# A change to a kernel

A Trainium2 kernel in raw Bass. Each change is traced through the code before it is run; then its result is given, and at the end why.

## The inputs

From the reference program:

~~~python
D_MODEL = 1024
BATCH = 1
SEQ = 1024
DEPTH = 1
D_MIX = D_MODEL
D_SGU = D_MIX // 2
SGU_GROUPS = 4
SGU_GROUP_DIM = D_SGU // SGU_GROUPS
CHUNK = 128
N_HEADS = 8
HEAD_DIM = (D_MIX - D_SGU) // N_HEADS
N_KV_HEADS = 2
GQA_GROUP = N_HEADS // N_KV_HEADS
ROT_DIM = HEAD_DIM // 4
ROPE_THETA = 500000.0
IDX_HEADS = 8
IDX_DIM = 64
TOPK_MAX = 256
Q_BLOCK = 128
D_FF = 4 * D_MODEL
EPS = 1e-6
COL_SIZES = (D_SGU, D_SGU,
             N_HEADS * HEAD_DIM,
             N_KV_HEADS * HEAD_DIM,
             N_KV_HEADS * HEAD_DIM,
             IDX_HEADS * IDX_DIM,
             IDX_DIM,
             IDX_HEADS)
D_IN = sum(COL_SIZES)
_first_inputs = first_inputs
_narrow_inputs = first_inputs
RWKV_WIDTH = D_MODEL // 2
RWKV_HEAD = 64
RWKV_HEADS = RWKV_WIDTH // RWKV_HEAD
DECAY_LORA = 64
AAA_LORA = 64
GATE_LORA = 128
LNX_EPS = 64e-5
DECAY_SCALE = math.exp(-0.5)
SSM_WIDTH = D_MODEL // 2
SSM_GROUP = 16
SSM_GROUPS = SSM_WIDTH // SSM_GROUP
SSM_STATE = 64
def setup_inputs(seed=0):
    out = dict(first_inputs(seed))
    for name, value in second_inputs(seed + 1).items():
        if name != "x":
            out[name + "_2"] = value
    return out
def setup_inputs(seed=0):
    import zlib
    import numpy as np
    out = dict(_drawn_inputs(seed))
    spreads = {}
    factors = {}
    for name, (base, spread) in spreads.items():
        noise = np.random.default_rng([zlib.crc32(name.encode()), seed]).standard_normal(out[name].shape)
        drawn = base * np.exp(spread * noise) if base else spread * noise
        out[name] = __import__('jax').numpy.asarray(drawn.astype(out[name].dtype))
    for name, factor in factors.items():
        out[name] = (out[name] * factor).astype(out[name].dtype)
    return out
~~~

## The kernel

This version passes the check below. Parts that the changes do not touch are left out, as marked.

~~~python
from contextlib import ExitStack, nullcontext
import numpy as np
import concourse.bass as bass
from concourse import mybir
P = 128
S = 1024
D = 1024
HALF = 512
KT = D // P
NT = S // P
D_SGU = 512
HEADS = 8
# ... lines 13 to 15 left out
FT = D_FF // P
# ... lines 17 to 19 left out
SHIFT_TILES = 14
# ... lines 21 to 37 left out
COLS = [
# ... lines 39 to 61 left out
        self.sem = nc.alloc_semaphore(name) if ctx is None else ctx.enter_context(nc.semaphore(name))
        self.n = 0
    def at(self, count):
        return self.n + count
class Share:
    def __init__(self, of, base, every=1):
        self.sem, self.of, self.base, self.every = of.sem, of, base, every
    def at(self, count):
        return self.of.n + self.base + self.every * count
# ... lines 71 to 75 left out
        self.psum = ctx.enter_context(nc.psum_tensor("psum", [P, 8, HALF], F32))
        self.ring = self.sbuf(ctx, "weight_ring", [P, RING, KT * P])
        self.cols = self.sbuf(ctx, "cols", [P, N_COLS])
# ... lines 79 to 82 left out
        self.slab_loaded = [self.flag(f"slab_loaded_{i}") for i in range(RING)]
        self.slab_used = self.flag("slab_used")
        self.slab_high = self.flag("slab_high")
        self.slab_split = self.flag("slab_split")
        self.tile_high = self.flag("tile_high")
        self.tile_split = self.flag("tile_split")
        self.part_free = self.flag("part_free")
        self.acc_free = self.flag("acc_free")
# ... lines 91 to 125 left out
    def stay_busy(self, pe, bank, times):
        for _ in range(times):
            pe.matmul(self.psum[:, bank, 0:P], self.const("ident"), self.const("ident"), start=True, stop=True)
# ... lines 129 to 133 left out
        at = COL_AT[name][0] + t
        return self.cols[:, at:at + n]
    def const(self, name):
        at, n = CONST_AT[name]
# ... lines 138 to 145 left out
    def wait(self, n=None):
        self.eng.wait_ge(self.of.sem, self.n if n is None else n)
# ... lines 148 to 151 left out
    sem, value = chain
# ... lines 153 to 164 left out
    weights, cols = after
# ... lines 166 to 169 left out
def rms_norm(nc, K, ctx, src, tiles, out, gain, bias=None, add=None, size=None, eps="eps",
             side=None, store=None):
# ... lines 172 to 280 left out
    psum = K.psum
# ... lines 282 to 297 left out
        _, after = K.turn_of_ring()
        by_pe = [s for s in range(FIRST_BY_PE, LATER) if (s - FIRST_BY_PE) % 2 == 0 or s > FIRST_BY_PE + 2 * (ALTERNATE - 1)]
        by_dve = [s for s in range(LATER) if s not in by_pe]
        at = {}
# ... lines 302 to 311 left out
                sp.dma_start(K.cols[:], K.dram["cols"]).then_inc(K.setup.sem, 16)
# ... lines 313 to 448 left out
        for f, many in ((landed[0], 16), (landed[1], 16), (K.load_done, 16), (K.slab_used, len(by_pe)), (K.sq_ready, KT),
                        (K.sq_used, KT), (K.pe_done, 4), (K.act_done, 4), (K.root_ready, 2), (row_kept, 2),
                        (w_val_landed, 16), (slab_added, len(by_dve))):
# ... lines 452 to 473 left out
def rotate_and_score(nc, K, x, parts, rot, cos, sin, packed, partner, score, val, w_idx, w_val, bits):
    N = 10
    weights = [K.dram["w_rot"][t] for t in ROT_ORDER]
    high, low = parts
    psum = K.psum
    used0, loaded0 = K.slab_used.n + RING, [f.n for f in K.slab_loaded]
    ahead, after = K.turn_of_ring()
# ... lines 481 to 485 left out
    with ExitStack() as ctx:
        w_high = K.sbuf(ctx, "weight_high", [P, 2, KT * P], F32R)
        w_low = K.sbuf(ctx, "weight_low", [P, 2, KT * P], F32R)
# ... lines 489 to 494 left out
        high0, split0, tile0, xhigh0, kept0 = K.slab_high.n, K.slab_split.n, K.tile_split.n, K.tile_high.n, K.acc_free.n + 2
# ... lines 496 to 502 left out
        def wait_used(eng, t):
            eng.wait_ge(K.slab_used.sem, used0 + t + 1)
# ... lines 505 to 514 left out
        with nc.Block(no_gpsimd_drain=True) as block:
# ... lines 516 to 656 left out
            def _(dve):
# ... lines 658 to 714 left out
                for t in range(N):
                    many = 2 * pairs_by_tile[t]
# ... lines 717 to 733 left out
    for f, many in ((mod_added, LATER), (unpacked, 32 * (N - len(LAST_ROTATED))), (values_made, NT),
                    (values_copied, NT)) + tuple((f, 16 * FIRST_BY_RING // 4) for f in landed):
# ... lines 736 to 742 left out
def select_and_gate(nc, K, parts, merged, score, bits, rot, found, cos, sin, packed):
    high, low = parts
# ... lines 745 to 752 left out
    ahead, after = K.turn_of_ring()
    assert ahead
    with ExitStack() as ctx:
# ... lines 756 to 760 left out
        w_high = K.sbuf(ctx, "weight_high", [P, 2, KT * P], F32R)
        w_low = K.sbuf(ctx, "weight_low", [P, 2, KT * P], F32R)
# ... lines 763 to 791 left out
        with nc.Block(no_gpsimd_drain=True) as block:
# ... lines 793 to 815 left out
            def _(pe):
                def tokens(n, k, first, last):
                    slot, cols, at = k // 2, slice(k % 2 * D_SGU, (k % 2 + 1) * D_SGU), slice(n * P, (n + 1) * P)
# ... lines 819 to 897 left out
            def _(act):
# ... lines 899 to 937 left out
                SQUARES = {4: 0, 6: 1, 7: 2, 8: 3, 12: 4, 16: 5, 17: 6, 18: 7}
# ... lines 939 to 1151 left out
def attend(nc, K, rot, val, never, found, out, gated):
# ... lines 1153 to 1159 left out
    banks = [(i, half) for i, (b, _) in enumerate(steps) for half in range(1 if b < 4 else 2)]
# ... lines 1161 to 1176 left out
        low = K.sbuf(ctx, "minus_max", [P, 2, HEADS])
# ... lines 1178 to 1189 left out
        psum = K.psum
# ... lines 1191 to 1468 left out
def mix_and_ffn(nc, K, x_twin, room_twin, hid_twin, weights, x_from, w_up, w_down, gain, bias, first, x_dram, kept, out=None, shared_block=None):
    OUTS, MIX, PAIRS, STEPS = 4, 2 * KT, FT // 2, 56
    SLOTS, REC = 6, 7 * HALF
    x_kept, p1_kept_dram, hid_dram, s2_dram = kept
    ahead, after = K.turn_of_ring()
    assert ahead
    halves = (slice(0, HALF), slice(HALF, S))
    (x, x_operand), (room, room_operand), (hid_b, hid_operand) = x_twin, room_twin, hid_twin
    psum = K.psum
    ones = K.const("ones")
# ... lines 1479 to 1483 left out
    if first:
        SQUARES = [("joined", KT), ("DVE", KT), ("DVE", OUTS), ("DVE", OUTS), ("DVE", OUTS), ("PE", KT), ("DVE", OUTS - 1),
                   ("PE", 1), ("PE", KT)]
        X2_0, X2_1, Y_0A, Y_1A, Y_1B, X3_1, Y_0E, Y_0L, X3_0 = range(9)
    else:
        SQUARES = [("DVE", OUTS), ("DVE", OUTS), ("DVE", OUTS), ("DVE", 2), ("PE", OUTS - 2)]
        Y_0A, Y_1A, Y_1B, Y_0E, Y_0L = range(5)
    begin, takers, counts = [], [], {"PE": 0, "DVE": 0}
    for who, many in SQUARES:
# ... lines 1493 to 1516 left out
    w_landed, tiles_by, w_adds_by = [], [], []
# ... lines 1518 to 1522 left out
    with ExitStack() as ctx:
# ... lines 1524 to 1527 left out
        pair_high, pair_low = pairs_operand[:, 0:KT * HALF], pairs_operand[:, KT * HALF:2 * KT * HALF]
        source = [(pair_high, pair_low), (late_operand[:, 0:KT * HALF], late_operand[:, KT * HALF:2 * KT * HALF])]
        flat_x, flat_r = (at[:].rearrange("p t s -> p (t s)") for at in (x, room))
        flat_x_operand, flat_r_operand = (at[:].rearrange("p t s -> p (t s)") for at in (x_operand, room_operand))
# ... lines 1532 to 1539 left out
        root_o_down, root_x_down, acc_early = parts[:, 0:2 * HALF], parts[:, 2 * HALF:4 * HALF], parts[:, 4 * HALF:5 * HALF]
# ... lines 1541 to 1560 left out
        (w_rounded, w_split, pair_rounded, pair_split) = K.slab_high, K.slab_split, K.tile_high, K.tile_split
        rounded0, split0, load0 = pair_rounded.n + MIX, pair_split.n + MIX, K.load_done.n
# ... lines 1563 to 1569 left out
        later_x_stored = K.shared_flag("ffn_later_x_stored")
# ... lines 1571 to 1574 left out
        SLABS, OPERANDS = MIX + PAIRS + 1, MIX + KT
# ... lines 1576 to 1581 left out
        tile_ended = Share(product, len(order))
# ... lines 1583 to 1593 left out
        def wait(eng, of, count):
            eng.wait_ge(of.sem, of.at(count))
# ... lines 1596 to 1603 left out
        loaded_next = [at + sum(16 if n < MIX else 32 for n in range(slot, SLABS, RING)) for slot, at in enumerate(loaded0)]
# ... lines 1605 to 1608 left out
        def wait_used(eng, n):
            if n < MIX:
                eng.wait_ge(K.slab_used.sem, used0 + n + 1)
            elif n == MIX:
                wait_product(eng, "p1", 0)
            else:
                wait_product(eng, "p2", n - MIX - 1)
        def wait_taken(eng, j):
            who, count = takers[j]
            wait(eng, {"PE": sq_summed, "DVE": acc_added}[who], count)
        def sq_at(j):
            if first and j < begin[Y_0A]:
                return tiles(flat_r, 8 + j % 2)
            if first and begin[X3_1] <= j < begin[Y_0E]:
                return tiles(pairs, 8 + j - begin[X3_1])
            return sq_down[j % 4]
# ... lines 1625 to 1634 left out
        def w_high(n):
            return parts_operand[:, (n % 2) * KT * P:(n % 2 + 1) * KT * P]
        def w_low(n):
# ... lines 1638 to 1641 left out
        def residual(h, t):
            return x[:, t, halves[h]]
        NORMED, AHEAD = OPERANDS + 5 + STEPS, SLABS + 2 * PAIRS + STEPS
        def next_high(h, t):
            return x_operand[:, t, halves[h]]
# ... lines 1647 to 1655 stand in the diff
                def load(n):
                    slot = n % RING
                    wait(sp, w_split, n - RING + 1)
                    if n < MIX:
                        sp.dma_start(K.ring[:, slot, :], weights[n % KT]).then_inc(K.slab_loaded[slot].sem, 16)
                        return
                    m = n - MIX
                    sp.dma_start(K.ring[:, slot, 0:HALF], w_up[max(m - 1, 0)][:, HALF:2 * HALF]) \
                        .then_inc(K.slab_loaded[slot].sem, 16)
                    sp.dma_start(K.ring[:, slot, HALF:2 * HALF], w_up[min(m, PAIRS - 1)][:, 0:HALF]) \
                        .then_inc(K.slab_loaded[slot].sem, 16)
                def keep_x(h):
# ... lines 1668 to 1671 left out
                    sp.dma_start(x_kept[:, :, halves[h]], x[:, :, halves[h]]).then_inc(x_stored.sem, 16)
# ... lines 1673 to 1783 left out
                for n in range(STEPS):
# ... lines 1785 to 1790 left out
                    if 50 <= n < 50 + RING and after is not None:
                        slab, cols = n - 50, after[1]
# ... lines 1793 to 1815 left out
            def _(pe):
# ... lines 1817 to 1873 left out
                def sum_squares(bank, group, begins=True, idle=0):
                    many = SQUARES[group][1]
                    for i in range(many):
                        j = begin[group] + i
                        K.stay_busy(pe, 4, idle)
                        wait(pe, sq_made, j + 1)
                        sum_of(bank, sq_at(j), begins=begins and i == 0, ends=i == many - 1).then_inc(sq_summed.sem, 1)
# ... lines 1881 to 1886 left out
                def early(what, m):
# ... lines 1888 to 1905 left out
                def down(what, n, u):
                    whi, wlo, hhi, hlo = sets[n % 2]
                    last = steps[n + 1][0] != what if n + 1 < STEPS else True
                    if what == "p65":
                        for slot, base, opens in ((1, 0, False), (0, OUTS, u == 0)):
                            for t in range(OUTS):
                                if slot == 0 and u == 0:
                                    wait(pe, c_added, t + 1)
                                pass_over(psum[:, base + t, :], (whi, wlo), slot * HALF + t * P, (hhi, hlo), slot, opens,
                                          u == PAIRS - 1, slot == 1).then_inc(tile_ended.sem, 1)
# ... lines 1916 to 1918 left out
                    for t in range(OUTS):
# ... lines 1920 to 1928 left out
                        mm.then_inc(tile_ended.sem, 1)
# ... lines 1930 to 1938 left out
                for m in range(PAIRS + 1):
                    wait(pe, w_split, MIX + m + 1)
# ... lines 1941 to 1990 left out
                sum_of(6, acc_early, ends=False)
# ... lines 1992 to 1998 stand in the diff
                def square(j, of):
                    if taken_first(j) is not None:
                        wait_taken(act, taken_first(j))
                    act.activation(sq_at(j), of, ACT.Square).then_inc(sq_made.sem, 1)
# ... lines 2003 to 2005 left out
                def log_of(to, bank):
                    logs.append(to)
                    act.activation(to, psum[:, bank, :], ACT.Ln, scale=1.0 / D, bias=K.col("eps")).then_inc(log_made.sem, 1)
                def root_of(to):
                    wait(act, log_made, len(logs))
                    act.activation(to, to, ACT.Exp, scale=-0.5).then_inc(root_made.sem, 1)
# ... lines 2012 to 2017 stand in the diff
                def round_source(half, k):
                    act.activation(tiles(source[half][0], k), room[:, k, halves[half]], ACT.Copy).then_inc(pair_rounded.sem, 1)
                def round_w(n):
                    act.wait_ge(K.slab_loaded[n % RING].sem, landed(n))
                    wait(act, w_split, 2)
                    wait_used(act, n - 2)
                    act.activation(w_high(n), K.ring[:, n % RING, :], ACT.Copy).then_inc(w_rounded.sem, 1)
# ... lines 2025 to 2036 left out
                def square_first_x(t):
                    act.wait_ge(added.sem, added0 + t + 1)
                    act.activation(tiles(o, t), residual(0, t), ACT.Square).then_inc(sq_made.sem, 1)
# ... lines 2040 to 2050 left out
                def shift_h(half, k):
                    if half == 0:
                        act.wait_ge(pair_split.sem, split0 + k + 1)
# ... lines 2054 to 2244 left out
                for n in range(STEPS):
# ... lines 2246 to 2258 left out
                    if 43 <= n < 47:
# ... lines 2260 to 2264 left out
                        square(begin[Y_1A] + t, tiles(y22, t) if first else residual(1, OUTS + t))
                    if n == 49:
                        for t in range(OUTS):
                            wait(act, c_added, 2 * OUTS + t + 1)
                            square(begin[Y_1B] + t, tiles(y12, t) if first else residual(1, t))
                    if n == 50:
                        load_log_table(3)
                    if n == 51:
                        wait(act, summed, 4 if first else 3)
                        root(((root_o_down if first else root_x_down)[:, halves[1]], 4))
# ... lines 2275 to 2280 stand in the diff
                        square(begin[Y_0E] + t, psum[:, t, :])
                        if t == 2:
                            load_log_table(0)
                    wait(act, sq_summed, 2)
                    root((root_o_down[:, halves[0]], 6))
                    for t in range(KT):
                        square_x(X3_0, 0, t, 3 * KT + t + 1)
# ... lines 2288 to 2299 stand in the diff
                    for t in range(KT):
                        round_normed(0, t, KT + t)
                else:
                    for t in range(OUTS):
                        wait(act, c_added, 3 * OUTS + t + 1)
                        square(begin[Y_0E] + t, residual(0, OUTS + t))
                        if t == 1:
                            load_log_table(2)
                    wait(act, sq_summed, counts["PE"])
                    root((root_x_down[:, halves[0]], 6))
# ... lines 2310 to 2339 left out
            def _(dve):
                def rest(high, low, of):
                    return dve.tensor_tensor(out=low, in0=of, in1=plain(high), op=ALU.subtract)
                def split_w(n):
# ... lines 2344 to 2346 left out
                    dve.tensor_copy(w_high(n), K.ring[:, n % RING, :]).then_inc(w_rounded.sem, 1)
                    rest_of_w(n)
                def rest_of_w(n):
                    wait(dve, w_rounded, n + 1)
                    rest(w_high(n), w_low(n), K.ring[:, n % RING, :]).then_inc(w_split.sem, 1)
                def wait_root(count):
                    wait(dve, root_made, count)
# ... lines 2354 to 2368 left out
                def add_square(group, i, to, opens):
                    j = begin[group] + i
                    wait(dve, sq_made, j + 1)
                    if opens:
                        dve.tensor_copy(to, sq_at(j)).then_inc(acc_added.sem, 1)
# ... lines 2374 to 2495 left out
                def rest_of_down(n):
                    whi, wlo, hhi, hlo = sets[n % 2]
# ... lines 2498 to 2514 left out
                def add_second(h, t, count):
                    add_scaled(h, t, output_of(h, t), 40, count, tmp_down, root_o_down, ALU.add if t < OUTS else ALU.subtract)
# ... lines 2517 to 2636 left out
                for n in range(STEPS):
                    if n == 16:
                        for t in range(OUTS):
                            wait(dve, tile_ended, tiles_by[14] + t + 1)
# ... lines 2641 to 2653 left out
                    if n == 49:
                        for t in range(OUTS):
                            wait(dve, tile_ended, tiles_by[47] + t + 1)
# ... lines 2657 to 2684 left out
                    if first and n >= 51:
                        for t in {51: (0,), 52: (1, 2), 53: (3, 4), 54: (5, 6), 55: (7,)}[n]:
                            add_second(1, t, 2 * KT + t)
# ... lines 2688 to 2692 left out
                    if n + 2 < STEPS:
                        add_down_weights(n + 2)
                if first:
                    def normed(half, t):
                        dve.scalar_tensor_tensor(out=hid_b[:, 2 * t + half, :], in0=residual(half, t), scalar=out(t),
                                                 in1=root_x_down[:, halves[half]], op0=ALU.mult, op1=ALU.mult) \
                            .then_inc(h_made.sem, 1)
# ... lines 2700 to 2728 stand in the diff
                        add_output(residual(0, OUTS + t), residual(0, OUTS + t), t, ALU.subtract)
                        if 1 <= t <= 2:
                            add_square(Y_0E, t - 1, acc_early, False)
                    wait(dve, dw_split, STEPS)
# ... lines 2733 to 2739 stand in the diff
                    (w_added_up, 3 * PAIRS + w_adds_by[-1]), (seeded, PAIRS), (c_made, 2 * PAIRS + (3 if first else 4) * OUTS), (t_hid, 3 * PAIRS),
                    (early_added, 0 if first else 3 * OUTS),
                    (sq_made, len(takers)), (acc_added, counts["DVE"]), (sq_summed, counts["PE"]), (tmp_made, made[0]),
                    (summed, 4 if first else 3), (root_made, 8 if first else 4), (log_made, 8 if first else 4),
                    (added, 4 * KT if first else MIX), (stored, 16 * KT if first else 0),
                    (later_x_stored, 16 if first else 0),
# ... lines 2746 to 2748 left out
        f.n += many
    for n in range(SLABS):
        K.slab_loaded[n % RING].n += 16 if n < MIX else 32
    for b, f in enumerate(p1_stored):
# ... lines 2753 to 2771 left out
def shift_and_features(nc, K, h, parts, parts_dram, decay_dram, gate_dram, mag, s5_dram, w_ahead, block):
    dram = K.dram
    high, low = parts
    gate, bonus = h[:, 0:WT, :], h[:, WT:2 * WT, :]
# ... lines 2776 to 2787 stand in the diff
    for j in range(WT):
        PE_EVENTS += [("rates", j, 0)] + ([("bonus", j - 1)] if j else []) + [("rates", j, 1), ("sums", j)]
# ... lines 2790 to 2803 left out
    with ExitStack() as ctx:
        def buf(name, shape):
            return K.sbuf(ctx, name, list(shape))
        w_high = K.sbuf(ctx, "weight_high", [P, 2, KT * P], F32R)
        w_low = K.sbuf(ctx, "weight_low", [P, 2, KT * P], F32R)
# ... lines 2809 to 2816 left out
        dt, are, small, em, theta, turns, cos, sin, half, t0, t1, nr, ar, ai, rden, cr, ci = (
            buf(n, (P, M)) for n in (
                "dt", "are", "dt_are", "expm1", "theta", "theta_turns", "cos_theta", "sin_theta", "sin_half", "s5_t0",
                "s5_t1", "nr", "abar_re", "abar_im", "rden", "coef_re", "coef_im"))
# ... lines 2821 to 2851 left out
        early = [K.shared_flag(f"landed_{g}") for g in range(2)]
# ... lines 2853 to 2865 left out
        def at(g):
            return slice(g * HALF, (g + 1) * HALF)
        def rkv(j, g):
            base = 1 + 3 * (j % 2)
            return [zm[:, base + i, at(g)] for i in range(3)]
# ... lines 2871 to 2877 stand in the diff
            eng.wait_ge(K.posted.sem, mixed0 + n + 1)
        def steps_of(n):
            j, i = (n - 4) // 3, (n - 4) % 3
            return (j, i) if n >= 4 and j < WT else (None, None)
        with nullcontext():
            @block.vector
            def _(dve):
                c = Chain(dve, K.dve_done)
                def done(event, ins):
                    assert c.step(ins) == dve_at[event]
# ... lines 2888 to 2894 stand in the diff
                    t, to = SHIFT_ORDER[n], zm[:, room_of(n), 1:S]
                    dve.wait_ge(K.acc_free.sem, free0 + n + 1)
                    dve.scalar_tensor_tensor(out=to, in0=banks(n).rearrange("p b f -> p (b f)")[:, 0:S - 1],
                                             scalar=K.col("mu", t), in1=to, op0=ALU.mult, op1=ALU.add) \
                        .then_inc(K.posted.sem, 1)
                def rates_and_run(j, g):
                    k = rkv(j, g)[1]
                    wait_mixed(dve, 3 + 3 * j)
                    if j:
                        dve.wait_ge(early[g].sem, early0[g] + EARLY * j)
# ... lines 2905 to 2912 left out
                    done(("before", j, g), dve.tensor_tensor(out=tmp[:, g, :], in0=run[:, g, :], in1=rate[:, g, :],
                                                             op=ALU.subtract))
# ... lines 2915 to 3024 left out
                def inputs_to_state(o):
                    if o == 0:
                        for g in range(2):
                            dve.wait_ge(early[g].sem, early0[g] + EARLY * WT)
# ... lines 3029 to 3081 left out
                        dve.tensor_tensor(out=first, in0=first, in1=skip_at[rows].rearrange("p (s q) c -> p s q c", q=2), op=ALU.add).then_inc(skip_added.sem, 1)
                done("one_less", dve.tensor_scalar(one_less[:], K.col("mu", 0, SHIFT_TILES), -1.0, 1.0, op0=ALU.mult,
# ... lines 3084 to 3090 stand in the diff
                        guard(j, 0)
                        guard(j, 1)
                    if n < SHIFT_TILES:
# ... lines 3094 to 3132 left out
            def _(sp):
                def load(n):
                    sp.wait_ge(K.slab_split.sem, split0 + n - RING + 1)
# ... lines 3136 to 3138 left out
                def load_next(slot):
                    sp.wait_ge(K.slab_split.sem, split0 + N - RING + slot + 1)
# ... lines 3141 to 3192 left out
                for n in range(N):
# ... lines 3194 to 3205 left out
                    if n >= SHIFT_TILES:
                        t = n - SHIFT_TILES
                        sp.wait_ge(K.acc_free.sem, free0 + n + 1)
# ... lines 3209 to 3229 left out
                for g in range(2):
                    sp.wait_ge(early[g].sem, early0[g] + EARLY * WT)
# ... lines 3232 to 3234 left out
            @block.tensor
            def _(pe):
# ... lines 3237 to 3253 stand in the diff
                    cols = slice(k * P, (k + 1) * P)
                    whi, wlo = w_ahead[n]
                    for m, (w, x) in enumerate(((whi, high), (whi, low), (wlo, high))):
                        mm = pe.matmul(banks(n)[:, g, :], w[:, cols], x[:, k, at(g)],
                                       start=(k == 0 and m == 0), stop=(k == KT - 1 and m == 2))
                    if g == 0 and k == KT - 1:
                        mm.then_inc(K.slab_used.sem, 1)
                def first_two():
# ... lines 3262 to 3267 stand in the diff
                            if k:
                                part_of_half(1, g, k - 1)
# ... lines 3270 to 3274 left out
                def rates(j, g):
                    cols = slice(j * P, (j + 1) * P)
                    if j or g:
                        pe.wait_ge(act_sem, act_at["a", j - (g == 0), 1 - g])
                    pe.matmul(psum[:, 4, :], up[0:64, 0, cols], zm[0:64, 0, at(g)], start=True, stop=True)
# ... lines 3280 to 3315 left out
                for n in range(N):
# ... lines 3317 to 3321 left out
                    if n == 25:
                        lags()
# ... lines 3324 to 3329 stand in the diff
                                gate_lora(j, g)
                    j, i = (n - 3) // 3, (n - 3) % 3
# ... lines 3332 to 3341 left out
            def _(act):
# ... lines 3343 to 3345 left out
                def keep(n):
                    wait_used(act, n)
                    if n < SHIFT_TILES:
                        t = SHIFT_ORDER[n]
                        if n >= 8:
                            j = (n - 2) // 3 - 2
                            for g in range(2):
                                act.wait_ge(early[g].sem, early0[g] + EARLY * (j + 1))
                            act.wait_ge(dve_sem, dve_at["bonus", j, 1, 1])
                        act.activation(zm[:, room_of(n), :], banks(n), ACT.Identity, scale=one_less[:, t:t + 1]) \
                            .then_inc(K.acc_free.sem, 1)
                    else:
                        t = n - SHIFT_TILES
                        if t < 2:
                            for g in range(2):
                                act.wait_ge(early[g].sem, early0[g] + EARLY * (WT - 1))
# ... lines 3362 to 3364 left out
                        act.activation(stage(t), banks(n), ACT.Sigmoid).then_inc(K.acc_free.sem, 1)
# ... lines 3366 to 3374 left out
                def square(j, g):
                    act.wait_ge(dve_sem, dve_at["kk", j, g])
                    if j:
                        act.wait_ge(dve_sem, dve_at["beta_end", j - 1, g])
                        act.wait_ge(early[g].sem, early0[g] + EARLY * j)
                    done(("square", j, g), act.activation(norm[:, g, :], kk[:, g, :], ACT.Square))
                def exps(j, g):
                    act.wait_ge(dve_sem, dve_at["before", j, g])
# ... lines 3383 to 3412 left out
                for n in range(N):
# ... lines 3414 to 3417 left out
                    if n == 22:
                        for g in range(2):
                            act.wait_ge(early[g].sem, early0[g] + EARLY * WT)
# ... lines 3421 to 3435 left out
                    if n >= 3 and j < WT:
# ... lines 3437 to 3441 left out
                            square(j, 1)
                            exps(j, 0)
# ... lines 3444 to 3450 stand in the diff
                    (early[0], EARLY * WT), (early[1], EARLY * WT), (late[0], LATE * WT), (late[1], LATE * WT),
                    (gates_stored[0], 8 * GATE_TILES), (gates_stored[1], 8 * GATE_TILES)):
        f.n += many
    for n in range(N):
        K.slab_loaded[n % RING].n += 16
def split_proj(dve, K, n, w_parts):
    dve.wait_ge(K.slab_loaded[n].sem, K.slab_loaded[n].n + 16)
    split(dve, (K.slab_high.sem, K.slab_high.n + n + 1), K.ring[:, n, 0:WT * P], w_parts[:, proj_slot(n, 0), :],
          w_parts[:, proj_slot(n, 1), :]).then_inc(K.slab_split.sem, 1)
def proj_slot(n, part):
    return 2 - 2 * (n % 2) + part
def rwkv_chunks(nc, K, parts_dram, con, decay, y, bonus, gate, room, more_room, u_tokens, u_dram, block, w_parts):
    H, LEVELS = HEADS, 4
    TURNS = 4
    with ExitStack() as ctx:
# ... lines 3466 to 3490 left out
        low = buf("a_low", (P, H, CH))
# ... lines 3492 to 3507 left out
        idle = buf("idle", (P, 3))
        log_of_eps = buf("log_of_eps", (P, 1))
        psum = K.psum
# ... lines 3511 to 3522 left out
        def bank_heads(bank, n=HD):
# ... lines 3524 to 3535 left out
        with nullcontext():
# ... lines 3537 to 3553 left out
            def _(pe):
# ... lines 3555 to 3560 left out
                def scores(n, jj):
                    x = parts[:, n % 2]
                    if jj == 0:
# ... lines 3564 to 3569 left out
                        banks = (6, 7)
                    else:
# ... lines 3572 to 3576 left out
                        banks = (4, 5)
                    for jp in range(2):
                        j = 2 * jj + jp
                        for c in range(2):
                            for odd in range(2):
                                cols = slice(jp * 256 + c * P, jp * 256 + (c + 1) * P)
# ... lines 3583 to 4106 left out
N_MASKS = (N_R - S) // P
def u2_tokens(nc, K, parts, room, con, decay, decay_dram, block):
    high, low = parts
    used0, loaded0 = K.slab_used.n, [f.n for f in K.slab_loaded]
    ahead, after = K.turn_of_ring()
    assert ahead and WT == RING
    with ExitStack() as ctx:
        K.sbuf(ctx, "gates_under_way", [P, 2 * S - 18 * CH])
        w_high = K.sbuf(ctx, "u_weight_high", [P, WT, KT * P], F32R)
        K.sbuf(ctx, "table_under_way", [P, 7, S])
        w_low = K.sbuf(ctx, "u_weight_low", [P, WT, KT * P], F32R)
# ... lines 4118 to 4122 left out
        high0, split0, ready0, copied0 = K.slab_high.n, K.slab_split.n, K.pe_done.n, K.act_done.n
        with nullcontext():
            @block.sync
            def _(sp):
# ... lines 4127 to 4130 left out
                for half, rows in enumerate((slice(0, HD), slice(HD, P))):
                    for at, to in ((0, 2 - 2 * half), (2, 2 * half), (4, 4)):
                        many = 2 if at < 4 else N_MASKS - 4
# ... lines 4134 to 4188 left out
def rwkv_output(nc, K, out, y, parts, w_parts, g_a, gate_dram, s5, s5_dram, u_dram, last_tile, block):
    N, B = KT, BLOCK
# ... lines 4191 to 4193 left out
    psum = K.psum
    used0, loaded0 = K.slab_used.n + RING, [f.n for f in K.slab_loaded]
    high0, split0, tile0, xhigh0 = K.slab_high.n, K.slab_split.n, K.tile_split.n, K.tile_high.n
    free0, gated0, load0, pool0 = K.acc_free.n + 2, K.posted.n + 2, K.load_done.n, K.pool_done.n
    ahead, after = K.turn_of_ring()
# ... lines 4199 to 4201 left out
    squared, normed, var_copied = (last_tile[n] for n in ("squared", "normed", "var_copied"))
    with nullcontext():
        landed = [K.shared_flag(f"landed_{n}") for n in range(4)]
        landed0 = [f.n for f in landed]
        def w_high(n):
            return w_parts[:, proj_slot(n, 0), :]
        def w_low(n):
# ... lines 4209 to 4220 left out
        def banks(n):
            return psum[:, 2 * (n % 2):2 * (n % 2) + 2, :]
        def wait_used(eng, n):
            eng.wait_ge(K.slab_used.sem, used0 + n + 1)
# ... lines 4225 to 4328 left out
    for f, many in ((K.slab_used, N), (K.slab_high, N), (K.slab_split, N), (K.tile_high, BY_ACT + WT), (K.tile_split, 2 * WT), (late_rounded, WT - BY_ACT),
                    (K.acc_free, N), (K.posted, N), (K.load_done, 16 * LOADS), (K.pool_done, 1), (landed[0], 16),
                    (landed[1], 16)):
# ... lines 4332 to 4334 left out
def ssm_blocks(nc, K, s5, u, y, block):
    mag, table, q, win_t, toeplitz = s5
    N, B, QUADS = SSM_TILES, BLOCK, SSM_TILES // 4
    psum = K.psum
    with ExitStack() as ctx:
# ... lines 4340 to 4344 left out
        idle = K.sbuf(ctx, "idle", [P, 1])
# ... lines 4346 to 4348 left out
        at, last_four = {}, {"outputs_ready": out_ready, "y_made": y_made}
# ... lines 4350 to 4498 left out
    N, ACCS, width = 2 * KT, 3, WT * P
    LAST = N - 1
    used0, accfree0, post0 = K.slab_used.n, K.acc_free.n + 2, K.posted.n + 2
    high0, split0, xhigh0, tile0 = K.slab_high.n, K.slab_split.n, K.tile_high.n, K.tile_split.n
# ... lines 4503 to 4505 left out
    psum = K.psum
    weights = [K.dram["w_glu"][n // 2 + KT * (n % 2)] for n in range(N)]
    ahead, after = K.turn_of_ring()
# ... lines 4509 to 4515 left out
        w_high = K.sbuf(ctx, "weight_high", [P, 2, width], F32R)
        w_low = K.sbuf(ctx, "weight_low", [P, 2, width], F32R)
        high, low = K.pair(ctx, "ys", [P, WT, S])
# ... lines 4519 to 4639 left out
    for f, many in ((K.slab_used, N), (K.acc_free, N), (K.posted, KT), (K.slab_high, N), (K.slab_split, N),
                    (K.tile_high, WT), (K.tile_split, WT)) + tuple((f, 16) for f in landed):
# ... lines 4642 to 4646 left out
        K = Core(nc, ctx, dram)
        full, narrow = KT * P, WT * P
        K.ring_order = [
            (dram["w_ada"], full), ([dram["w_rot"][t] for t in ROT_ORDER], full), (dram["w_v"], full),
            (dram["w_out"], full), ([dram["w_shift"][t] for t in SHIFT_ORDER], full), (dram["w_u2"], full),
            (dram["w_rwkv_proj"], narrow), ([dram["w_glu"][n // 2 + KT * (n % 2)] for n in range(2 * KT)], narrow),
            (dram["w_out2"], full),
        ]
        K.passing = []
# ... lines 4656 to 4746 left out
        at, n = CONST_AT[name]
# ... lines 4748 to 4781 left out
    cols = np.concatenate([columns(vec[name]) for name, _ in COLS], axis=1)
# ... lines 4783 to 4801 left out
        at = R_AT[name][0] + i * m.shape[1]
# ... lines 4803 to 4833 left out
def kernel(**inputs):
# ... lines 4835 to 4838 left out
    dram = {k[3:]: nc.dram_tensor(k, a.shape, mybir.dt.from_np(a.dtype), kind="ExternalInput").ap()
            for k, a in arrays.items()}
    name, shape = _OUT
    dram["out"] = nc.dram_tensor(name, shape, F32, kind="ExternalOutput").ap()
# ... lines 4843 to 4845 left out
~~~

## The check

Each version is built for the chip and then run in the instruction-level simulator with its race detector on. The run must end, and the outputs must be finite and agree with the reference within bounds. A version can fail by a data race, a semaphore race, a deadlock, NaN or inf, wrong values, a read of memory that it has not written, or a refusal by the build. The simulator fills memory that was never written with NaN and refuses most reads of bytes that still belong to an earlier tile.

## Change 1, to the kernel above

~~~diff
--- before.py
+++ after.py
@@ -1647,9 +1647,19 @@
         def next_low(h, t):
             return hid_operand[:, 2 * t + h, :]
         def next_w(n):
-            at = slice(n * KT * P, (n + 1) * KT * P)
-            return pair_high[:, 0:4 * HALF][:, at], pair_high[:, 4 * HALF:8 * HALF][:, at]
-        ahead_of_next = [next_w(n) for n in range(2)] if first else None
+            at = (8, 12, 0)[n] * HALF
+            return flat_r_operand[:, at:at + 2 * HALF], flat_r_operand[:, at + 2 * HALF:at + 4 * HALF]
+        BEGUN = 2
+        squares_before = sq_made.n
+        def sum_last_squares(pe, many):
+            for t in many:
+                if t < 4:
+                    K.stay_busy(pe, 7, 2)
+                pe.wait_ge(sq_made.sem, squares_before + begin[X3_0] + t + 1)
+                pe.matmul(psum[:, 4, :], ones, sq_at(begin[X3_0] + t), start=t == 0, stop=t == KT - 1).then_inc(sq_summed.sem, 1)
+        def sum_later_squares(pe):
+            sum_last_squares(pe, range(4, KT))
+        ahead_of_next = ([next_w(n) for n in range(3)], BEGUN, sum_later_squares) if first else None
         with nc.Block(no_gpsimd_drain=True) if shared_block is None else nullcontext(shared_block) as block:
             @block.sync
             def _(sp):
@@ -1992,7 +2002,7 @@
                 sum_squares(6, Y_0L, begins=False)
                 if first:
                     sum_squares(5, X3_1)
-                    sum_squares(7, X3_0, idle=2)
+                    sum_last_squares(pe, range(4))
             @block.scalar
             def _(act):
                 relus = [0]
@@ -2012,6 +2022,10 @@
                 def root(which):
                     log_of(*which)
                     root_of(which[0])
+                def round_next_w(n):
+                    act.wait_ge(K.slab_loaded[n].sem, loaded_next[n] + 16)
+                    wait(act, tile_ended, tiles_by[STEPS - 2])
+                    act.activation(next_w(n)[0], K.ring[:, n, :], ACT.Copy).then_inc(w_rounded.sem, 1)
                 def round_normed(h, t, count):
                     wait(act, h_made, 2 * KT + count + 1)
                     act.activation(next_high(h, t), hid_b[:, 2 * t + h, :], ACT.Copy).then_inc(pair_rounded.sem, 1)
@@ -2275,6 +2289,8 @@
                     if first and n >= 52:
                         for t in {52: (0,), 53: (1, 2), 54: (3, 4), 55: (5, 6, 7)}[n]:
                             square_x(X3_1, 1, t, 2 * KT + t + 1)
+                            if n == 55 and t < 7:
+                                round_next_w(t - 5)
                 if first:
                     for t in range(OUTS):
                         wait(act, tile_ended, tiles_by[STEPS - 2] + t + 1)
@@ -2288,12 +2304,15 @@
                         if t == 1:
                             wait(act, sq_summed, KT + 2)
                             root((root_x_down[:, halves[1]], 5))
-                    wait(act, later_x_stored, 16)
-                    for t in range(KT):
+                        if t == 3:
+                            wait(act, later_x_stored, 16)
+                            for early in range(BEGUN):
+                                round_normed(1, early, early)
+                    for t in range(BEGUN, KT):
                         round_normed(1, t, t)
                         if t == 3:
                             wait(act, sq_summed, 2 * KT + 2)
-                            log_of(root_x_down[:, halves[0]], 7)
+                            log_of(root_x_down[:, halves[0]], 4)
                         if t == 5:
                             root_of(root_x_down[:, halves[0]])
                     wait(act, stored, 16 * KT)
@@ -2700,29 +2719,35 @@
                     def rest_of_normed(half, t, count):
                         dve.wait_ge(pair_rounded.sem, pair_rounded.at(NORMED + count + 1))
                         rest(next_high(half, t), next_low(half, t), hid_b[:, 2 * t + half, :]).then_inc(pair_split.sem, 1)
-                    def split_next_w(n):
+                    def rest_of_next_w(n):
                         high, low = next_w(n)
-                        dve.wait_ge(K.slab_loaded[n].sem, loaded_next[n] + 16)
-                        dve.tensor_copy(high, K.ring[:, n, :]).then_inc(w_rounded.sem, 1)
                         wait(dve, w_rounded, AHEAD + n + 1)
                         rest(high, low, K.ring[:, n, :]).then_inc(w_split.sem, 1)
+                    def normed_tiles(half, many):
+                        for t in many:
+                            normed(half, t)
+                            if t > many[0]:
+                                rest_of_normed(half, t - 1, (1 - half) * KT + t - 1)
+                        rest_of_normed(half, many[-1], (1 - half) * KT + many[-1])
+                    rest_of_next_w(0)
                     for t in range(OUTS - 1):
                         add_square(Y_0E, t, acc_early, False)
-                    wait(dve, tile_ended, tiles_by[STEPS - 1])
-                    split_next_w(0)
-                    split_next_w(1)
-                    wait_root(6)
-                    for t in range(KT):
-                        add_second(0, t, 3 * KT + t)
+                    rest_of_next_w(1)
                     wait(dve, dw_split, STEPS)
                     wait(dve, dh_split, STEPS)
-                    for half, root_at in ((1, 7), (0, 8)):
-                        wait_root(root_at)
-                        for t in range(KT + 1):
-                            if t < KT:
-                                normed(half, t)
-                            if t:
-                                rest_of_normed(half, t - 1, (1 - half) * KT + t - 1)
+                    dve.wait_ge(K.slab_loaded[2].sem, loaded_next[2] + 16)
+                    dve.tensor_copy(next_w(2)[0], K.ring[:, 2, :]).then_inc(w_rounded.sem, 1)
+                    rest_of_next_w(2)
+                    wait_root(6)
+                    for t in range(6):
+                        add_second(0, t, 3 * KT + t)
+                    wait_root(7)
+                    normed_tiles(1, range(BEGUN))
+                    for t in range(6, KT):
+                        add_second(0, t, 3 * KT + t)
+                    normed_tiles(1, range(BEGUN, KT))
+                    wait_root(8)
+                    normed_tiles(0, range(KT))
                 else:
                     for t in range(OUTS):
                         wait(dve, tile_ended, tiles_by[STEPS - 2] + t + 1)
@@ -2733,7 +2758,7 @@
                     wait_root(4)
                     for t in range(KT):
                         write_out(0, t)
-    for f, many in ((w_rounded, AHEAD + (2 if first else 0)), (w_split, AHEAD + (2 if first else 0)),
+    for f, many in ((w_rounded, AHEAD + (3 if first else 0)), (w_split, AHEAD + (3 if first else 0)),
                     (pair_rounded, NORMED + (2 * KT if first else 0)), (pair_split, NORMED + (2 * KT if first else 0)),
                     (product, len(order) + tiles_by[-1]), (kept_by_act, 3 * PAIRS + 3 * OUTS), (relus_done, 4 * PAIRS),
                     (hidden_made, 4 * PAIRS), (h_made, (4 if first else 2) * KT), (h_shifted, 2 * KT if first else 0), (t_made, 4), (x_stored, 32),
@@ -2776,12 +2801,14 @@
     N = SHIFT_TILES + GATE_TILES
     psum = K.psum
     used0, loaded0 = K.slab_used.n + RING, [f.n for f in K.slab_loaded]
-    high0, split0, tile0 = K.slab_high.n - 2, K.slab_split.n - 2, K.tile_split.n - 2 * KT
+    high0, split0, tile0 = K.slab_high.n - len(w_ahead[0]), K.slab_split.n - len(w_ahead[0]), K.tile_split.n - 2 * KT
     free0, mixed0, load0 = K.acc_free.n + 2, K.posted.n + 2, K.load_done.n
     pe_sem, act_sem, dve_sem = K.pe_done.sem, K.act_done.sem, K.dve_done.sem
     pe0, act0, dve0 = K.pe_done.n, K.act_done.n, K.dve_done.n
     ahead, after = K.turn_of_ring()
     assert ahead
+    w_ahead, begun, sum_later_squares = w_ahead
+    AHEAD = len(w_ahead)
     PE_EVENTS = [("gate", j, g) for j in range(WT) for g in range(2)]
     ACT_EVENTS = ["gate_in", "decay_in"] + [("gate", j, g) for j in range(WT) for g in range(2)]
     DVE_EVENTS = ["one_less"]
@@ -2871,7 +2898,8 @@
         def stage(t):
             return zm[:, t % 2, :]
         def banks(n):
-            return psum[:, 2 * (n % 2):2 * (n % 2) + 2, :]
+            at = 4 + 2 * n if n < 2 else 2 * (n % 2)
+            return psum[:, at:at + 2, :]
         def wait_used(eng, n):
             eng.wait_ge(K.slab_used.sem, used0 + n + 1)
         def wait_mixed(eng, n):
@@ -2888,7 +2916,8 @@
                     c.wait()
                 def split_w(n):
                     dve.wait_ge(K.slab_loaded[n % RING].sem, loaded0[n % RING] + 16 * (n // RING + 1))
-                    wait_used(dve, n - 2)
+                    if n - 2 >= AHEAD:
+                        wait_used(dve, n - 2)
                     split(dve, (K.slab_high.sem, high0 + n + 1), K.ring[:, n % RING, :], w_high[:, n % 2, :],
                           w_low[:, n % 2, :]).then_inc(K.slab_split.sem, 1)
                 def mix(n):
@@ -3084,7 +3113,7 @@
                                                    op1=ALU.add))
                 dve.wait_ge(K.load_done.sem, load0 + 32)
                 for n in range(N):
-                    if n + 2 < N:
+                    if AHEAD <= n + 2 < N:
                         split_w(n + 2)
                     j, i = steps_of(n)
                     if i == 1:
@@ -3237,17 +3266,18 @@
                 c = Chain(pe, K.pe_done)
                 def product(n, inside=None):
                     pe.wait_ge(K.slab_split.sem, split0 + n + 1)
-                    if n < SHIFT_TILES + 2:
+                    if n >= SHIFT_TILES + 2:
+                        pe.wait_ge(K.acc_free.sem, free0 + n - 1)
+                    elif n >= 4:
                         wait_mixed(pe, n - 2)
-                    else:
-                        pe.wait_ge(K.acc_free.sem, free0 + n - 1)
+                    whi, wlo = w_ahead[n] if n < AHEAD else (w_high[:, n % 2, :], w_low[:, n % 2, :])
                     for k in range(KT):
                         if k == KT // 2 and inside:
                             inside()
                         cols = slice(k * P, (k + 1) * P)
-                        for m, (w, x) in enumerate(((w_high, high), (w_high, low), (w_low, high))):
+                        for m, (w, x) in enumerate(((whi, high), (whi, low), (wlo, high))):
                             for g in range(2):
-                                mm = pe.matmul(banks(n)[:, g, :], w[:, n % 2, cols], x[:, k, at(g)],
+                                mm = pe.matmul(banks(n)[:, g, :], w[:, cols], x[:, k, at(g)],
                                                start=(k == 0 and m == 0), stop=(k == KT - 1 and m == 2))
                     mm.then_inc(K.slab_used.sem, 1)
                 def part_of_half(n, g, k):
@@ -3262,6 +3292,8 @@
                     pe.wait_ge(K.slab_split.sem, split0 + 2)
                     for g in (1, 0):
                         for k in range(KT + 1):
+                            if g == 1 and k == begun:
+                                sum_later_squares(pe)
                             if k < KT:
                                 pe.wait_ge(K.tile_split.sem, tile0 + (1 - g) * KT + k + 1)
                                 part_of_half(0, g, k)
@@ -3324,6 +3356,7 @@
                     if n == 2:
                         pe.wait_ge(K.load_done.sem, load0 + 32)
                         pe.wait_ge(act_sem, act_at["decay_in"])
+                        wait_mixed(pe, 1)
                     if n in (2, 3):
                         for j in (2 * n - 4, 2 * n - 3):
                             for g in range(2):
@@ -3444,7 +3477,7 @@
                         if i == 2:
                             invert(j)
                             exps(j, 1)
-    for f, many in ((K.slab_used, N), (K.slab_high, N - 2), (K.slab_split, N - 2),
+    for f, many in ((K.slab_used, N), (K.slab_high, N - AHEAD), (K.slab_split, N - AHEAD),
                     (K.acc_free, N), (K.posted, SHIFT_TILES), (K.load_done, 32 + 16 * LOADS), (win_turned, 2), (lag_made, 1), (stage_copied, 16),
                     (skip_added, 2), (stage_stored, 96), (made_stored, 16), (K.pe_done, len(PE_EVENTS)),
                     (K.act_done, len(ACT_EVENTS)), (decay_stored, 32 * WT),
~~~

### Trace

**Step 1, the hunks.**
1. `next_w(n)` moves from `pair_high` to `flat_r_operand`. The offsets are 8, 12 and 0 times HALF, for three slabs. New `BEGUN = 2`, `squares_before`, `sum_last_squares` (banks 4 and 7) and `sum_later_squares`. `ahead_of_next` becomes a triple.
2. PE sums only four X3_0 squares in the FFN, into bank 4.
3. ACT gains `round_next_w`, called at n = 55 for slabs 0 and 1.
4. ACT rounds two half-1 tiles inside the X3_0 square loop. The last log reads bank 4.
5. The DVE tail is reordered. The wait on `tiles_by[STEPS - 1]` goes, and slab 2 is rounded and split there.
6. Totals of `w_rounded` and `w_split` go from +2 to +3.
7. In the shift function, `high0`/`split0` subtract `len(w_ahead[0])`, and the triple is unpacked.
8. `banks(0)` is 4,5 and `banks(1)` is 6,7. Later products keep 0..3.
9. `split_w` starts at slab 3. `product` reads `w_ahead` for n = 2, and its bank waits change.
10. `first_two` calls the remaining sums at g = 1, k = 2. `wait_mixed(pe, 1)` is added at n = 2, and the end totals use `AHEAD`.

**Step 2, addresses of `next_w`.** KT*P = 1024 = 2*HALF. Slab 0: high 8..10, low 10..12 HALF. Slab 1: high 12..14, low 14..16. Slab 2: high 0..2, low 2..4. `room` is indexed `[:, k, halves]` for KT tiles of S, so it flattens to 16 HALF. Everything fits and nothing overlaps.

**Step 3, who still reads those bytes?** The removed wait, `wait(dve, tile_ended, tiles_by[STEPS - 1])`, stood before writes into `pair_high`. The new ACT write waits `tiles_by[STEPS - 2]`. The ACT loop waits `tiles_by[STEPS - 2] + t + 1` for the last step's tile t, so index 54 covers all tiles through step 54. Step 55 uses `sets[1]` and step 54 uses `sets[0]`. If 8..16 HALF of room is `sets[0]`, the wait is exact. If it is `sets[1]`, it is a race. The definition of `sets` is left out. The old full wait before writing pairs suggests that the last step's operands lie in pairs, which would leave room free of them.

**Step 4, slab 2 at room 0..4.** DVE's `tensor_copy(next_w(2)[0], ...)` follows `add_square(Y_0E, 0..2)`. That covers the last step's tiles 0, 1 and 2, because ACT squares `psum[:, t, :]` after each tile. Tile 3 is covered only by `wait_root(6)`, which comes afterwards. So the copy is safe only if 0..4 is not an operand of step 55. The owner is left out, and no printed line puts `sets[1]` there. If these bytes hold half-1 outputs, their reader `add_second(1, 7)` stands earlier on DVE. This stays the largest open risk.

**Step 5, semaphore counts.** Slabs 0 and 1 are rounded by ACT, bringing `w_rounded` to AHEAD+1 and AHEAD+2. DVE waits both values before it adds AHEAD+3 itself, so the third increment cannot stand in for ACT's. `w_split` gains three in order, and both totals say +3. The shift side subtracts `len(w_ahead[0])` while `w_ahead` is still the triple. Its element 0 is the list of three, so 3 is subtracted. PE waits `split0 + 2` in `first_two` for slabs 0 and 1, and `split0 + n + 1` in `product`: slab 2 at three. `split_w(3)` waits `high0 + 4`, the first new increment. The end adds N - 3.

**Step 6, sums of squares.** `sq_summed` reaches 2 before bank 6 is logged, KT+2 after X3_1, and needs 2*KT+2 after X3_0. Four increments come in the FFN and four in `first_two`, so the total is unchanged. The late waits use `squares_before`, taken before `f.n += many`, so they do not drift. `start=t == 0` and `stop=t == KT - 1` make one group in bank 4. Does another matmul with start hit bank 4 in between? `stay_busy` now uses bank 7. `first_two` begins with g = 1, banks 5 and 7, so the partial sum survives.

**Step 7, bank handover.** Bank 5 holds the X3_1 sum that ACT logs for root 7. The product into bank 5 waits for tile_split 1, whose `normed(1, 0)` follows `wait_root(7)`. Bank 4's product needs the first half-0 tile, behind `wait_root(8)`, which follows the log of bank 4. Bank 6 was logged for root 6. Product 2 enters banks 0,1 after `first_two` has waited for the half-0 tiles, product 3 enters 2,3 after `wait_mixed(pe, 1)`, and both the half-0 `normed` and mix(1) are on DVE after all `add_second(0, t)` reads. `wait_mixed(pe, 1)` also frees 4..7 before gate_lora. Product 4 reuses 0,1 after mix 2, and product 5 uses 2,3 after mix 3. For n >= 16 the acc_free wait stands.

**Step 8, can the new interleaving lock?** DVE: add 0..5, root 7, normed(1,0), normed(1,1), rest 0 and 1, add 6 and 7. ACT: squares 0..3, root 7 made at t = 1, rounds 0 and 1 at t = 3, squares 4..7. ACT's rounds need `h_made`, which needs adds 0..5 and root 7: available. Rest 1 needs ACT's second round: available. Squares 4..7 reuse `sq_down` after sums 0..3, which PE issues in the FFN. PE does tiles 0 and 1, then sums 4..7 before waiting for tile 2. DVE's adds 6 and 7 need nothing from PE then. ACT's wait for 2*KT+2 comes after all its squares. No cycle.

**Step 9, x overwritten early?** `round_normed(1, 0)` writes x_operand of half 1. `wait(act, later_x_stored, 16)` now stands directly before it, and `h_made` shows that normed has read that tile. Square 4 onwards reads half 0 only. Closed.

**Step 10, buffers of the shift function.** `split_w(3)` has no wait on used, but it comes at DVE iteration 1, after mix(0). Mix waits `acc_free`, and ACT's keep waits product 0. The late sums precede product 0's end. Slabs 5 and 6 wait for 3 and 4 to be used, matching their two slots. SP's early loads against late readers of `sq_down`, and against `w_ahead` in room, cannot be settled, since the allocations and waits are left out.

**Step 11, legality.** ACT and DVE write F32R views in SBUF, and the matmul operands are sliced to P columns of 1024. The Trainium skill's PSUM page says a start matmul clears its whole bank on the written quadrants; step 6 keeps each such start away from open groups.

**Step 12, weighing.** Counts, banks and progress all close. The riskiest new access is the write of the three slabs into room beside step 55. The ACT part is held by `wait(act, tile_ended, tiles_by[STEPS - 2])`, while slab 2's copy stands behind `wait(dve, dw_split, STEPS)` and `wait(dve, dh_split, STEPS)`. The forecast is a pass, with a data race on room or `sq_down` as the main alternative.

Verdict before the run: it passes the check (chance of passing: 66 in 100).

### Result

The version passed the check. It also gave the right result on a Trainium2 chip.

## Why change 1 passed

A near version failed with a data race:

~~~text
PsumBankConflict: PSUM bank conflict (core 0): Activation READ(psum) and the earlier PE WRITE(psum) both use PSUM bank 6, partitions 0-31, and nothing orders them: the earlier instruction is PE instruction #4659 and engine Activation is only synchronized with PE instructions through #4649.
Prior Instruction I-9172 :  PE Matmult out=[dt.float32@psum_set+3072:[[4096, 128], [1, 128]]] in=[dt.float32@consts_set:[[640, 128], [1, 128]], dt.float32@consts_set:[[640, 128], [1, 128]]] start_tensor_calc=True stop_tensor_calc=True tile_size=(128, 128) tile_position=(0, 0) 
[cut]
~~~

From that version to this one:

~~~diff
--- before.py
+++ after.py
@@ -1654,5 +1654,6 @@
         def sum_last_squares(pe, many):
             for t in many:
-                K.stay_busy(pe, 6, 2)
+                if t < 4:
+                    K.stay_busy(pe, 7, 2)
                 pe.wait_ge(sq_made.sem, squares_before + begin[X3_0] + t + 1)
                 pe.matmul(psum[:, 4, :], ones, sq_at(begin[X3_0] + t), start=t == 0, stop=t == KT - 1).then_inc(sq_summed.sem, 1)
~~~

The delicate place is the idle `K.stay_busy` bank, because its matmuls write that bank, and with `start=True`, while no other engine waits for them. Bank 4 now holds the running sum. `K.stay_busy(pe, 7, 2)` keeps the idle writes off bank 6, which ACT logs through `root((root_o_down[:, halves[0]], 6))` after `wait(act, sq_summed, 2)`.

The near version had `K.stay_busy(pe, 6, 2)`. After `sum_squares(5, X3_1)`, whose squares ACT had already made, PE reaches the idle pair of t = 0 before any wait on an X3_0 square, so nothing orders it against ACT's read. The message names PE's write of bank 6 (`psum_set+3072`, 6 x 512) with the same constant as both operands. The ACT log is the likely reader, since the message does not print it. The rule is in the message and on the PSUM page: two engines on one bank and quadrant must be ordered.

Bank 7 has no ACT log in this tail any more (`log_of` now takes 4), but `banks(1)` is 6 and 7. At `k == begun` of g = 1, the `part_of_half(1, g, k - 1)` of the iteration before (k = 1) has already opened bank 7. `if t < 4` stops the later idle starts from overwriting that group. Bank 7 without that guard was not run.

The trace in hindsight. The forecast was right. Steps 6 and 7 decided it, though only in part. One sentence claims too much: step 11 says that step 6 keeps each start away from open groups, but step 6 checks bank 4 alone. Step 6 names bank 7 for `stay_busy` and banks 5 and 7 for g = 1, yet protects only bank 4's sum. It never quotes `if t < 4`, the line that protects product 1's open group in bank 7. No step asks whether PE's idle writes are ordered against ACT's log of bank 6. Steps 3, 4 and 10 rested on left-out lines (`sets`, allocations, load waits); the pass settles those doubts about room and `sq_down` for this version, and the chip gave the right result too.

To carry over. When a sum moves to another PSUM bank or is split across two phases, check the filler matmuls' bank in each phase against every unordered reader and every accumulation group already open there.
